# A change to a kernel

A Trainium2 kernel in Tile. Each change is traced through the code before it is run; then its result is given, and at the end why.

## The inputs

From the reference program:

~~~python
D_MODEL = 1024
BATCH = 1
SEQ = 1024
DEPTH = 2
GRID_W = 64
CTX_LEN = 256
EPS = 1e-6
N_MOD = 6
RET_HEADS = 4
RET_DK = 128
RET_DV = 128
RET_CHUNK = 128
ROPE_BASE = 10000.0
FNET_GROUPS = 4
FNET_CH = 128
DN_HEADS = 4
DN_DK = 128
DN_DV = 128
DN_CHUNK = 64
DN_CONV = 3
SGU_GROUPS = 4
SGU_CH = 128
SGU_CHUNK = 128
MOE_GROUPS = 4
MOE_EXP_PER_GROUP = 8
MOE_EXPERTS = MOE_GROUPS * MOE_EXP_PER_GROUP
MOE_TOP_K = 2
MOE_HIDDEN = 512
MOE_BLOCK = 128
RET_QK = RET_HEADS * RET_DK
RET_V = RET_HEADS * RET_DV
FNET_W = FNET_GROUPS * FNET_CH
E_K = RET_QK
E_V = 2 * RET_QK
E_G = 2 * RET_QK + RET_V
E_F = 2 * RET_QK + 2 * RET_V
EVEN_IN = E_F + FNET_W
EVEN_MIX = RET_V + FNET_W
DN_QK = DN_HEADS * DN_DK
DN_V = DN_HEADS * DN_DV
SGU_W = SGU_GROUPS * SGU_CH
O_K = DN_QK
O_V = 2 * DN_QK
O_Z = 2 * DN_QK + DN_V
O_A = O_Z + DN_V
O_U = O_A + 4 * DN_HEADS
O_S = O_U + SGU_W
ODD_IN = O_S + SGU_W
ODD_MIX = DN_V + SGU_W
kernel_name = 'hybrid_prefix_diffusion_block'
F32 = jnp.float32
~~~

The reference program's inputs, by name, type and shape:

~~~text
x: float32 [1, 1024, 1024]
c: float32 [1, 1024]
ctx: float32 [1, 256, 1024]
c_ctx: float32 [1024]
norm1_w: float32 [2, 1024]
norm2_w: float32 [2, 1024]
ada_w: float32 [2, 1024, 6144]
ada_b: float32 [2, 6144]
even_w_in: float32 [1, 1024, 2560]
ret_decay_logit: float32 [1, 2, 4]
ret_gn_w: float32 [1, 512]
even_w_out: float32 [1, 1024, 1024]
odd_w_in: float32 [1, 1024, 3088]
dn_conv_w: float32 [1, 3, 1536]
dn_a_log: float32 [1, 2, 4]
dn_dt_bias: float32 [1, 2, 4]
dn_norm_w: float32 [1, 128]
sgu_w: float32 [1, 4, 128, 128]
sgu_b: float32 [1, 4, 128]
odd_w_out: float32 [1, 1024, 1024]
router_g_w: float32 [2, 1024, 4]
router_g_b: float32 [2, 4]
router_e_w: float32 [2, 1024, 32]
router_e_b: float32 [2, 32]
moe_w_gate: float32 [2, 32, 1024, 512]
moe_w_up: float32 [2, 32, 1024, 512]
moe_w_down: float32 [2, 32, 512, 1024]
final_norm_w: float32 [1024]
~~~

## The kernel

This version passes the check below. Parts that the changes do not touch are left out, as marked.

~~~python
import math
from contextlib import ExitStack
import numpy as np
import concourse.bass as bass
import concourse.tile as tile
from concourse import mybir
F32 = mybir.dt.float32
F32R = mybir.dt.float32r
BF16 = mybir.dt.bfloat16
F16 = mybir.dt.float16
I32 = mybir.dt.int32
AF = mybir.ActivationFunctionType
OP = mybir.AluOpType
AX = mybir.AxisListType
PSUM = bass.MemoryType.PSUM
DRAM = bass.MemoryType.DRAM
P = 128
D = 1024
KD = D // P
# ... lines 20 to 29 left out
OUTW, SLOTS, DMAM, POOLQ, THIRD = 0, ("x", "c0", "cy", "kx1", "R32"), 0, 0, 1
# ... lines 31 to 76 left out
class InOrder:
    def __init__(self, core, name, engine, keep):
        self.core, self.name, self.engine, self.keep, self.last = core, name, engine, keep, None
    def __getattr__(self, op):
        def call(*a, **k):
            r = getattr(self.engine, op)(*a, **k)
            if self.keep:
                if self.last is not None:
                    self.core.emit.after(r, self.last)
                self.last = r
            self.core.note(self.name, op, a, k)
            if LOG is not None:
# ... lines 89 to 91 left out
class Ordered:
    PLAIN = (AF.Copy, AF.Identity, AF.Square)
    def __init__(self, emit, nc):
        self.emit = emit
        names = ("tensor", "vector", "scalar", "gpsimd", "sync")
        for i, n in enumerate(names):
            setattr(self, n, InOrder(self, n, getattr(nc, n), i < 3))
        self.t = dict.fromkeys(names, 0.0)
        self.done, self.used, self.slots, self.bufs = {}, {}, {}, {}
        self.end, self.dma, self.table = 0.0, 0.0, None
    def cost(self, eng, op, out, ins, func):
# ... lines 103 to 110 left out
        if eng == "scalar":
            c = 0.02 + n / 1060
            if func is not None and func not in self.PLAIN and func != self.table:
# ... lines 114 to 117 left out
    def free(self, tag, m):
        for key, l in self.slots.items():
            if key.startswith(tag + "_"):
# ... lines 121 to 123 left out
    def note(self, eng, op, a, k):
# ... lines 125 to 129 left out
        acc = k.get("accum_out")
        ins = [x for x in aps if x is not out and x is not acc]
# ... lines 132 to 134 left out
        if out.space != DRAM and out.name not in self.done:
# ... lines 136 to 140 left out
            l.append(out.name)
        start = max(self.t[eng], ready) if eng != "gpsimd" or POOLQ else ready
        free = self.t[eng]
# ... lines 144 to 156 left out
        if acc is not None:
# ... lines 158 to 162 left out
        self.gen, self.prio, self.low, self.when, self.n, self.at, self.over = gen, prio, low, when, 0, 0.0, False
        self.slots = ()
class Weave:
    def __init__(self, core):
        self.core, self.live = core, []
    def start(self, gen, prio, low=False, when=None, after=None):
        x = Part(gen, prio, low, when)
        if after is not None:
            x.at = self.core.done[after.name]
        self.live.append(x)
        self.live.sort(key=lambda x: x.prio)
        return x
    def step(self, x):
# ... lines 176 to 178 left out
        x.at, x.slots = self.core.end, ()
        if y is self:
# ... lines 181 to 184 left out
        elif y is not None:
# ... lines 186 to 189 left out
    def able(self, x):
        return x.when is None or x.when()
# ... lines 192 to 212 left out
    def finish(self, *xs):
        self.until(lambda: all(x.over for x in xs))
# ... lines 215 to 220 left out
class Emit:
# ... lines 222 to 234 left out
    def rsqrt_steps(self, pool, x, n, name, scale=1.0, eps=EPS):
        v = self.nc.vector
        xe = pool.tile([P, n], F32, name=name + "_x", tag=name + "_x")
        xh = pool.tile([P, n], F32, name=name + "_h", tag=name + "_h")
        y = pool.tile([P, n], F32, name=name + "_y", tag=name + "_y")
        s = xe
        v.tensor_scalar(out=xe, in0=x, scalar1=scale, scalar2=eps, op0=OP.mult, op1=OP.add)
        yield
        v.tensor_scalar(out=xh, in0=xe, scalar1=-0.5, scalar2=None, op0=OP.mult)
        v.tensor_scalar(out=s.bitcast(I32), in0=xe.bitcast(I32), scalar1=1, scalar2=None, op0=OP.logical_shift_right)
# ... lines 245 to 247 left out
        for _ in range(3):
            v.tensor_tensor(out=s, in0=y, in1=y, op=OP.mult)
            yield
            v.tensor_tensor(out=s, in0=s, in1=xh, op=OP.mult)
            yield
            v.scalar_tensor_tensor(out=y, in0=s, scalar=1.5, in1=y, op0=OP.add, op1=OP.mult)
            yield
        return y
    def after(self, inst, other):
        self.tc.add_manual_dep(inst.ins, other.ins.name, mybir.DependencyInfo(mybir.DependencyClass.NoSync, mybir.DependencyReason.DATA), reason="order")
    def split(self, pool, raw, shape, name, after=None):
        hi = pool.tile(shape, F32R, name=name + "h", tag=name + "h")
        lo = pool.tile(shape, F32R, name=name + "l", tag=name + "l")
        a = self.nc.scalar.activation(hi, raw, AF.Copy)
        b = self.nc.vector.tensor_tensor(out=lo, in0=raw, in1=hi.bitcast(F32), op=OP.subtract)
        if after:
            self.after(a, after[0])
            self.after(b, after[1])
# ... lines 266 to 277 stand in the diff
            self.cst = st.enter_context(tc.tile_pool(name="cst", bufs=1))
            self.dr = st.enter_context(tc.tile_pool(name="dr", bufs=1, space=DRAM))
            self.rt = st.enter_context(tc.tile_pool(name="rt", bufs=1))
            self.consts()
            self.ada_setup()
            self.xs = [self.t["ctx"][0, 0:128], self.t["ctx"][0, 128:256]] + [self.t["x"][0, i * 128:(i + 1) * 128] for i in range(8)]
            self.rawn = 2112
            self.tags = {"op": ("op", 2), "lg": ("lg", 1)}
            with tc.tile_pool(name="raw", bufs=4, reuse_waits="tile") as self.raw:
                self.layer0_a()
                if upto <= 1:
                    return
                self.layer0_b()
                if upto <= 2:
                    self.nc.sync.dma_start(self.dbg["x1"], self.x1_d)
                    self.nc.sync.dma_start(self.dbg["h2"], self.h2_d)
                    self.nc.sync.dma_start(self.dbg["lgt"], self.lgt)
                    return
# ... lines 296 to 301 left out
    def consts(self):
# ... lines 303 to 307 left out
        self.one = self.cst.tile([P, 1], F32, name="one1")
        nc.vector.memset(self.one, 1.0)
# ... lines 310 to 323 left out
    def ada_begin(self, c):
# ... lines 325 to 330 left out
        nc.scalar.activation(self.cs[:, :, 0:2], cc.rearrange("p a k -> p k a"), AF.Silu)
    def ada_steps(self, layer, blk, pool, ps):
        nc, t = self.nc, self.t
        box = {}
        def step(k):
            w = self.raw.tile([P, self.rawn], F32, name="raw", tag="raw")[:, 0:2048]
# ... lines 337 to 357 left out
            S, A, nw = [(self.Sc, self.Ac, self.n1c), (self.S2c, None, None), (None, self.A2c, self.n2c)][blk]
            for i in range(2):
                if S is not None:
                    nc.vector.tensor_copy(col(S[:, layer, i]), tv[:, :, 2 * blk:2 * blk + 2, i])
                if A is not None:
                    j = 2 if blk == 0 else 0
                    nc.vector.scalar_tensor_tensor(out=col(A[:, layer, i]), in0=tv[:, :, j:j + 2, i], scalar=1.0, in1=col(nw[:, layer]), op0=OP.add, op1=OP.mult)
# ... lines 365 to 369 left out
    def bcast(self, pool, src, name, bufs=None):
# ... lines 371 to 399 left out
    def modulate(self, layer, i, hT, xt):
# ... lines 401 to 403 left out
        hi, lo = [h[:, :, o:o + P] for h in hT[b]]
# ... lines 405 to 407 left out
        nc.scalar.activation(hi, xt, AF.Copy)
        nc.vector.tensor_tensor(out=lo, in0=xt, in1=hi.bitcast(F32), op=OP.subtract)
    def hT_pool(self, st, name):
        hp = st.enter_context(self.tc.tile_pool(name=name, bufs=1, reuse_waits="tile"))
        return [tuple(hp.tile([P, KD, n], F32R, name=f"{name}{x}{b}") for x in "hl") for b, (t0, n) in enumerate(BLKS)]
    def wpiece(self, pool, W, c0, n=2):
        nc = self.nc
        raw = self.raw.tile([P, self.rawn], F32, name="raw", tag="raw")[:, 0:KD * n * P].rearrange("p (k c) -> p k c", k=KD)
# ... lines 416 to 418 left out
    def layer0_a(self):
# ... lines 420 to 427 left out
        pool = lambda s, **k: s.enter_context(tc.tile_pool(reuse_waits="tile", **k))
        with ExitStack() as st:
            self.hst = ExitStack()
            h01 = pool(self.hst, name="hT", bufs=1)
            self.ada_begin(pool(st, name="ada", bufs=1))
            h2 = pool(st, name="hT2", bufs=1)
            hT = [tuple((h2 if b == 2 else h01).tile([P, KD, n], F32R, name=f"hT{x}{b}") for x in "hl") for b, (t0, n) in enumerate(BLKS)]
# ... lines 435 to 437 left out
            wsp = pool(st, name="w", bufs=3)
            sg = pool(st, name="sg", bufs=2)
            ps = pool(st, name="ips", bufs=1, space=PSUM)
            bg = []
            with ExitStack() as s2:
# ... lines 443 to 450 left out
                def wv_half(h):
                    raw = self.raw.tile([P, self.rawn], F32, name="raw", tag="raw")[:, 0:2048].rearrange("p (k c) -> p k c", k=KD)
                    nc.sync.dma_start(raw, W[:, 1024 + h * 256:1280 + h * 256].rearrange("(k p) c -> p k c", p=P))
                    c = slice(h * 256, h * 256 + 256)
# ... lines 455 to 457 left out
                for i, f in enumerate(self.ada_steps(0, 0, sg, ps)):
# ... lines 459 to 463 left out
                self.modulate(0, 0, hT, xt.pop(0))
                wv_half(1)
                xt[2] = self.norm_T(wk, ps, xload(2))
                self.modulate(0, 1, hT, xt.pop(1))
                for blk in ((0, 1), (0, 2), (1, 0), (1, 1), (1, 2)):
                    bg += self.ada_steps(*blk, sg, ps)
                for i in range(10):
                    if i + 3 < 10:
                        xt[i + 3] = self.norm_T(wk, ps, xload(i + 3))
                    if i + 2 < 10:
                        self.modulate(0, i + 2, hT, xt.pop(i + 2))
                    b, o = self.place(i)
                    acc = ps.tile([P, 512], F32, name="acc", tag="acc", bufs=4)
                    for c in (slice(0, 256), slice(256, 512)) if i == 0 else (slice(0, 512),):
                        for k in range(KD):
                            self.mm3(acc[:, c], hT[b][0][:, k, o:o + P], hT[b][1][:, k, o:o + P], wvh[:, k, c], wvl[:, k, c], k == 0, k == KD - 1)
# ... lines 480 to 482 left out
                    if i >= 5:
                        bg.pop(0)()
            self.inproj0(st, hT, W, wsp, sg, ps, bg, pool)
    def inproj0(self, st, hT, W, wsp, sg, ps, bg, pool):
        tc, nc, t = self.tc, self.nc, self.t
        rp = pool(st, name="rp", bufs=1)
        fst = ExitStack()
# ... lines 490 to 500 left out
        for g in range(4):
            ch_todo.setdefault(g + 1, []).append(lambda g=g: ch_todo.setdefault(g + 2, []).insert(0, self.fnet(g, ft[g], fp, ps, chcs, tok, tokc)))
# ... lines 503 to 507 left out
        for u, (s, b) in enumerate(units):
# ... lines 509 to 524 left out
            acc = ps.tile([P, 512], F32, name="acc", tag="acc", bufs=4)
            for k in range(KD):
                self.mm3(acc[:, 0:n], wh[:, k, :], wl[:, k, :], hT[b][0][:, k, :], hT[b][1][:, k, :], k == 0, k == KD - 1)
# ... lines 528 to 531 left out
            if bg and (b or s % 2):
                bg.pop(0)()
            if ret:
                ret.pop(0)()
            if s == 15 and b < 2:
                drain(self.load_wout(None, t["even_w_out"][0], self.wsc, [(1,), (0, 3)][b], self.wo_at))
            if b == 2:
                for f in ch_todo.pop(s, []):
# ... lines 540 to 542 left out
    def evac0(self, what, ch, b, t0, n, acc, sg, rope):
# ... lines 544 to 553 left out
        else:
            nc.scalar.activation(e[:, 0:n], acc[:, 0:n], AF.Silu if what == "g" else AF.Copy)
        nc.gpsimd.dma_start(dst[ch * P:(ch + 1) * P, t0:t0 + n], e[:, 0:n])
    def fnet(self, g, ft, fp, ps, chcs, tok, tokc):
# ... lines 558 to 571 left out
        A, S = OP.add, OP.subtract
        c = float(np.sqrt(np.float64(0.5)))
        re, im = slice(0, 128), slice(128, 256)
        tt(out=Y[:, 0:4], in0=X[:, 0:4], in1=X[:, 4:8], op=A)
        tt(out=Y[:, 4:8], in0=X[:, 0:4], in1=X[:, 4:8], op=S)
        Z = fp.tile([P, 8, 256], F32, name="fx", tag="fx")
        tt(out=Z[:, 0:2], in0=Y[:, 0:2], in1=Y[:, 2:4], op=A)
        tt(out=Z[:, 2:4], in0=Y[:, 0:2], in1=Y[:, 2:4], op=S)
        tt(out=Z[:, 4, re], in0=Y[:, 4, re], in1=Y[:, 6, im], op=A)
        tt(out=Z[:, 4, im], in0=Y[:, 4, im], in1=Y[:, 6, re], op=S)
        tt(out=Z[:, 6, re], in0=Y[:, 4, re], in1=Y[:, 6, im], op=S)
        tt(out=Z[:, 6, im], in0=Y[:, 4, im], in1=Y[:, 6, re], op=A)
        M = ac
        tt(out=M[:, 0], in0=Y[:, 5], in1=Y[:, 7], op=S)
        tt(out=M[:, 1], in0=Y[:, 5], in1=Y[:, 7], op=A)
        tt(out=Z[:, 5, re], in0=M[:, 0, re], in1=M[:, 1, im], op=A)
        tt(out=Z[:, 5, im], in0=M[:, 0, im], in1=M[:, 1, re], op=S)
        tt(out=Z[:, 7, re], in0=M[:, 1, re], in1=M[:, 0, im], op=A)
        tt(out=Z[:, 7, im], in0=M[:, 1, im], in1=M[:, 0, re], op=S)
        G = fp.tile([P, 8, 256], F32, name="fx", tag="fx")
        tt(out=G[:, 0], in0=Z[:, 0], in1=Z[:, 1], op=A)
        tt(out=G[:, 4], in0=Z[:, 0], in1=Z[:, 1], op=S)
        tt(out=G[:, 2, re], in0=Z[:, 2, re], in1=Z[:, 3, im], op=A)
        tt(out=G[:, 2, im], in0=Z[:, 2, im], in1=Z[:, 3, re], op=S)
        tt(out=G[:, 6, re], in0=Z[:, 2, re], in1=Z[:, 3, im], op=S)
        tt(out=G[:, 6, im], in0=Z[:, 2, im], in1=Z[:, 3, re], op=A)
        stt = v.scalar_tensor_tensor
        stt(out=G[:, 1], in0=Z[:, 5], scalar=c, in1=Z[:, 4], op0=OP.mult, op1=A)
        stt(out=G[:, 5], in0=Z[:, 5], scalar=-c, in1=Z[:, 4], op0=OP.mult, op1=A)
        stt(out=G[:, 3, re], in0=Z[:, 7, im], scalar=c, in1=Z[:, 6, re], op0=OP.mult, op1=A)
        stt(out=G[:, 3, im], in0=Z[:, 7, re], scalar=-c, in1=Z[:, 6, im], op0=OP.mult, op1=A)
        stt(out=G[:, 7, re], in0=Z[:, 7, im], scalar=-c, in1=Z[:, 6, re], op0=OP.mult, op1=A)
        stt(out=G[:, 7, im], in0=Z[:, 7, re], scalar=c, in1=Z[:, 6, im], op0=OP.mult, op1=A)
# ... lines 605 to 649 left out
    def ret_begin(self, ps):
        tc, nc = self.tc, self.nc
        self.b0 = ExitStack()
        b0 = self.b0.enter_context(tc.tile_pool(name="b0", bufs=1, side="right", reuse_waits="tile"))
# ... lines 654 to 656 left out
        wk = self.wk0 = self.b0.enter_context(tc.tile_pool(name="wk0", bufs=2, side="right", reuse_waits="tile"))
        order = [1, 0] + list(range(9, 1, -1))
        st = [None]
        def step(j):
# ... lines 661 to 664 left out
            self.ret_step(new, st[0], kv, 1)
            nc.gpsimd.dma_start(self.SB_d[nn], new.rearrange("p h c -> p (h c)"))
            st[0] = new
# ... lines 668 to 684 left out
    def ret_step(self, new, old, kv, d):
        if old is None:
# ... lines 687 to 690 left out
    def layer0_b(self):
        tc, nc, t = self.tc, self.nc, self.t
        pool = lambda s, **k: s.enter_context(tc.tile_pool(reuse_waits="tile", **k))
        with ExitStack() as st:
            b1 = pool(st, name="b1", bufs=1)
            wk = pool(st, name="wk", bufs=2)
            ps = pool(st, name="bps", bufs=1, space=PSUM)
            self.SF = None
            m, o = {}, {}
            for s in range(12):
# ... lines 701 to 705 left out
                if 0 < s < 11:
                    drain(self.out_rows(0, wk, 1 if s < 3 else 0))
                    x = self.outproj(0, wk, ps, s - 1, *m.pop(s - 1))
                    drain(self.out_norm(0, wk, s - 1, x))
                    o[s - 1] = x
                if s > 1:
                    drain(self.router(0, wk, ps, s - 2, o.pop(s - 2), s - 2, 1 if s < 4 else 0))
# ... lines 713 to 716 left out
    def load_wout(self, pool, W, scales, qs=(1, 0, 3, 2), at={}):
        nc = self.nc
        for q in qs:
            nh, kh = divmod(q, 2)
            raw = self.raw.tile([P, self.rawn], F32, name="raw", tag="raw")[:, 0:2048].rearrange("p (k c) -> p k c", k=4)
            nc.sync.dma_start(raw, W[kh * 512:(kh + 1) * 512, nh * 512:(nh + 1) * 512].rearrange("(k p) c -> p k c", p=P))
            yield raw,
            hi, lo = at.get(q) or [pool.tile([P, 4, 512], F32R, name=f"wo{x}{q}") for x in "hl"]
            self.wo[nh, kh] = (hi, lo)
            if scales[kh * 4] is None:
                nc.scalar.activation(hi, raw, AF.Copy)
                yield
                nc.vector.tensor_tensor(out=lo, in0=raw, in1=hi.bitcast(F32), op=OP.subtract)
                yield
            else:
                for k in range(4):
                    s = scales[kh * 4 + k]
                    nc.scalar.activation(hi[:, k], raw[:, k], AF.Copy, scale=s)
                    yield
                    nc.vector.scalar_tensor_tensor(out=lo[:, k], in0=raw[:, k], scalar=s, in1=hi[:, k].bitcast(F32), op0=OP.mult, op1=OP.subtract)
# ... lines 737 to 751 left out
    def ret_chunk(self, wk, ps, n):
# ... lines 753 to 761 left out
        for d, S in ((0, SF), (1, SB)):
            if S is not None:
# ... lines 764 to 770 left out
        for h in range(4):
            l = [(qd[:, d, h, :], S[:, h, :]) for d, S in ((0, SF), (1, SB)) if S is not None] + [(sm[:, h, :], vv[:, h, :])]
            for i, (a, b) in enumerate(l):
# ... lines 774 to 811 left out
    def outproj(self, layer, wk, ps, n, mh, ml, between=lambda: None):
# ... lines 813 to 816 left out
        for nh in range(2):
            op = ps.tile([P, 512], F32, name="op", tag=self.tags["op"][0], bufs=self.tags["op"][1])
            for i, k in enumerate((4, 5, 6, 7, 0, 1, 2, 3)):
                wh, wl = self.wo[nh, k // 4]
                self.mm3(op, mh[:, k, :], ml[:, k, :], wh[:, k % 4, :], wl[:, k % 4, :], i == 0, i == KD - 1, between)
            c = slice(nh * 512, nh * 512 + 512)
# ... lines 823 to 840 left out
    def router(self, layer, wk, ps, i, x, n, which):
# ... lines 842 to 854 left out
        xT = wk.tile([P, KD, P], F32, name="h2T", tag="h2T", bufs=1)
        for half in range(2):
# ... lines 857 to 859 left out
            nc.scalar.activation(xT[:, half * 4:half * 4 + 4], tp, AF.Copy)
# ... lines 861 to 863 left out
        for k in range(KD):
            nc.tensor.matmul(lg, lhsT=xT[:, k, :], rhs=self.wra[:, k, :], start=(k == 0), stop=(k == KD - 1))
        v.scalar_tensor_tensor(out=self.lgt[:, i, :], in0=lg, scalar=self.rn.pop(n), in1=self.rk, op0=OP.mult, op1=OP.add)
    def chunk_T(self, pool, src, n, tag, bufs=None):
# ... lines 868 to 870 left out
    def flat(self, pool, src, tag, bufs=None):
# ... lines 872 to 874 left out
    def route_begin(self, layer, t0):
        nc, t = self.nc, self.t
        rt = self.rt
        NT = 10 - t0
        f = lambda n, *sh, dt=F32: rt.tile([P, *sh], dt, name=n, tag=n)
        self.lgt, self.tokg, self.key, self.gx8 = f("lgt", NT, 36), f("tokg", NT, 2, 2), f("key", 2, NT), f("rank", 2, NT)
        self.lsum, self.crun, self.cnt = f("lsum", 64), f("crun", 32), f("cnt", 32)
        self.sidx, self.gidx, self.desc = f("sidx", 32, dt=I32), f("gidx", 32, dt=I32), f("desc", 8)
# ... lines 883 to 888 left out
    def route_part(self, ps, a, n, tag):
# ... lines 890 to 892 left out
        NT = self.lgt.shape[1]
        last = a + n == NT
        tl = slice(a, a + n)
        scr = self.raw.tile([P, self.rawn], F32, name="raw", tag="raw")
        at = [0]
# ... lines 898 to 914 left out
        def first_max(x, k, ds):
# ... lines 916 to 918 left out
            tt(out=e, in0=e, in1=bc(ds[:, None, :], n, k), op=OP.mult)
            red(out=r, in_=e, op=OP.max, axis=AX.X)
            tt(out=o, in0=bc(ds[:, None, :], n, k), in1=bc(r[:, :, None], n, k), op=OP.is_equal)
# ... lines 922 to 936 left out
        for o in (o1, o2):
            f = sm(n, 4, 8)
            tt(out=f, in0=bc(og[:, :, :, None], n, 4, 8), in1=bc(o[:, :, None, :], n, 4, 8), op=OP.mult)
            oh.append(f.rearrange("p n g e -> p n (g e)"))
# ... lines 941 to 955 left out
        if last:
# ... lines 957 to 962 left out
        Bs = [sm(P) for _ in range(2 if n == 1 else 3)]
# ... lines 964 to 972 left out
        def add(col):
            c = slice(col, col + 32)
            if a == 0:
                v.tensor_copy(self.lsum[:, c], ls[:, c])
            else:
                tt(out=self.lsum[:, c], in0=ls[:, c], in1=self.lsum[:, c], op=OP.add)
# ... lines 979 to 981 left out
        if last:
            self.route_dve = self.slot_index(self.rt, self.lsum[:, 0:32], self.sidx, self.gidx, 32)
# ... lines 984 to 1004 left out
    def route_end(self, wk, xp, ps):
        nc = self.nc
        v = nc.vector
        NT = self.lgt.shape[1]
# ... lines 1009 to 1011 left out
        def sm(*sh, dt=F32):
            n[0] += 1
            return xp.tile([P, *sh], dt, name=f"v{n[0]}")
        self.ovi, self.ovl, self.osi, self.ogi = sm(32, dt=I32), sm(2, 20), sm(20, dt=I32), sm(20, dt=I32)
# ... lines 1016 to 1052 left out
        v.memset(self.ovl, 0.0)
        g = NT // 2
        ind = sm(g, 2, 20)
        for q in range(4):
# ... lines 1057 to 1066 left out
            tt(out=self.ovl, in0=ls, in1=self.ovl, op=OP.add)
        self.slot_index(xp, self.ovl[:, 0], self.osi, self.ogi, 20)
    def slot_index(self, w, lf, sidx, gidx, n):
# ... lines 1070 to 1073 left out
        v.tensor_copy(sidx, e)
        return v.tensor_scalar(out=gidx, in0=sidx, scalar1=1, scalar2=None, op0=OP.arith_shift_right)
    def moe(self, layer, t0, tail=None):
        tc, nc, t = self.tc, self.nc, self.t
        v = nc.vector
        NT = 10 - t0
# ... lines 1080 to 1083 left out
        with ExitStack() as st:
            pool = lambda **k: st.enter_context(tc.tile_pool(reuse_waits="tile", **k))
# ... lines 1086 to 1090 left out
            xp = pool(name="xp", bufs=1)
            ps = pool(name="mps", bufs=1, space=PSUM)
            NX = 3
            xe = []
            for i in range(NX):
                xe.append(xp.tile([P, D], F32, name=f"xe{i}"))
                nc.gpsimd.memset(xe[i], 0.0)
            nw = [0]
            def load(src):
                nw[0] += 1
                if nw[0] <= NW:
                    w = mw.tile([P, 2048], F32, name="mx", tag="mx", bufs=NW)
                elif nw[0] % 3:
                    w = self.raw.tile([P, self.rawn], F32, name="raw", tag="raw")[:, 0:2048]
                else:
                    w = mw.tile([P, 2048], F32, name="mw", tag="mw")
                w = w.rearrange("p (k c) -> p k c", k=4)
                nc.sync.dma_start(w, src.rearrange("o (k p) c -> p (o k) c", p=P))
                return w
            def gather(x, idx):
                nc.gpsimd.indirect_dma_start(out=x, out_offset=None, in_=h2, in_offset=bass.IndirectOffsetOnAxis(ap=idx, axis=0),
                                             bounds_check=h2.shape[0] - 1, oob_is_err=False)
            def scatter(y, idx):
                nc.gpsimd.indirect_dma_start(out=self.y2_d, out_offset=bass.IndirectOffsetOnAxis(ap=idx, axis=0), in_=y, in_offset=None,
                                             bounds_check=2 * NR - 1, oob_is_err=False)
            def halves(e):
                r = [W[e, h * 512:(h + 1) * 512, :] for W in (WG, WU) for h in range(2)]
                return r + [WD[e, :, h * 512:(h + 1) * 512] for h in range(2)]
            head = [(self.route_act, self.route_dve)] * 6
            def parts(w):
                for k in range(0, 4, 2):
# ... lines 1122 to 1131 stand in the diff
                        nc.tensor.transpose(tp[:, k, :], x[:, (h * 4 + k) * P:(h * 4 + k + 1) * P], self.ident)
# ... lines 1133 to 1148 stand in the diff
                v.tensor_tensor(out=a, in0=a, in1=u, op=OP.mult)
                return a
            def act_T(a):
                tp = ps.tile([P, 4, P], F32, name="at", tag="tp", bufs=2)
                for k in range(4):
                    nc.tensor.transpose(tp[:, k, :], a[:, k * P:(k + 1) * P], self.ident)
                return self.split(wk, tp, [P, 4, P], "aT")
            def down(aT, w, gate):
                y = wk.tile([P, D], F32, name="ye", tag="ye", bufs=NY)
# ... lines 1158 to 1174 stand in the diff
                return act(*acc), w[4:]
            def second(e, a, w):
                y = down(act_T(a), w, self.lsum[:, 32 + e:33 + e])
                scatter(y, self.sidx[:, e:e + 1])
            gather(xe[0], self.gidx[:, 0:1])
            cur = first(0)
            over = self.route_end(wk, xp, ps)
# ... lines 1182 to 1219 stand in the diff
            with tc.For_i(4, nov, 1) as j:
                v.scalar_tensor_tensor(out=sel, in0=self.iota[:, None, 0:20].to_broadcast([P, 2, 20]), scalar=jc, in1=self.ovl, op0=OP.is_equal, op1=OP.mult)
                v.tensor_reduce(out=one, in_=sel, op=OP.add, axis=AX.X)
# ... lines 1223 to 1229 stand in the diff
    def layer1_ws(self):
        nc = self.nc
        W = self.t["odd_w_in"][0]
        self.ws = []
        for cols in ([(2576, 264)], [(2840, 248), (2048, 16)]):
            raw = self.raw.tile([P, 2112], F32, name="raw", tag="raw")
            r3 = raw.rearrange("p (k c) -> p k c", k=KD)
            o = 0
            for c0, m in cols:
                nc.sync.dma_start(r3[:, :, o:o + m], W[:, c0:c0 + m].rearrange("(k p) c -> p k c", p=P))
                o += m
            hi, lo = [self.wring.tile([P, 2112], F32R, name="wr" + x, tag="raw") for x in "hl"]
            self.after(nc.scalar.activation(hi, raw, AF.Copy), self.moe_act)
            nc.vector.tensor_tensor(out=lo, in0=raw, in1=hi.bitcast(F32), op=OP.subtract)
            self.ws.append([w.rearrange("p (k c) -> p k c", k=KD) for w in (hi, lo)])
    def layer1(self):
        tc, nc, t = self.tc, self.nc, self.t
# ... lines 1247 to 1261 left out
        pool = lambda s, **k: s.enter_context(tc.tile_pool(reuse_waits="tile", **k))
        self.tags = {"op": ("acc", 2), "lg": ("x", 3)}
        with ExitStack() as s1:
            h12 = pool(s1, name="hU", bufs=1)
            h0st, ckst = ExitStack(), ExitStack()
            h0 = pool(h0st, name="hU0", bufs=1, side="right")
            hT = [tuple((h12 if b else h0).tile([P, KD, n], F32R, name=f"hU{x}{b}") for x in "hl") for b, (t0, n) in enumerate(BLKS)]
# ... lines 1269 to 1271 left out
            with ExitStack() as st:
                raw = pool(st, name="raw1", bufs=2)
                cp = pool(st, name="cp1", bufs=1)
                sg = pool(st, name="sg1", bufs=2)
                self.abt = cp.tile([P, 10, 16], F32, name="abt")
                self.smv = cp.tile([P, 8, 4, 2], F32, name="smv")
                s2 = ExitStack()
                rest = self.boundary(pool(s2, name="nx1", bufs=2), sg, ps, hT)
                self.inproj1(hT, raw, cp, sg, ps, pool, h0st, ckst, wo_at, rest, s2)
# ... lines 1281 to 1285 left out
    def out0(self, b1, wk, ps, wo_at):
# ... lines 1287 to 1291 left out
        for i in range(10):
# ... lines 1293 to 1295 left out
            if 0 < i < 9:
                n = ORDER1[i - 1]
                drain(self.out_rows(1, wk, 0))
                hh[i - 1] = self.outproj(1, wk, ps, n, *self.mm.pop(i - 1))
                drain(self.out_norm(1, wk, n, hh[i - 1]))
            if i > 1:
                drain(self.router(1, wk, ps, i - 2, hh.pop(i - 2), ORDER1[i - 2], 0))
                if i - 2 in (2, 5, 7):
                    drain(self.route_part(ps, *{2: (0, 3, "c0"), 5: (3, 3, "c0"), 7: (6, 2, "c0")}[i - 2]))
    def out1(self, b1, wk, ps, wo_at):
# ... lines 1306 to 1311 left out
        for i in range(8):
            n = ORDER1[i]
            wv.until(lambda: i in self.mm and all(x.over for x in self.routers[:max(0, i - 2)]))
            wv.finish(rows, *w[:2 if i == 0 else 4])
            self.outing = i
            x = self.outproj(1, wk, ps, n, *self.mm.pop(i), wv.pump)
            for l, g in ((self.norms, self.out_norm(1, wk, n, x)), (self.routers, self.router(1, wk, ps, i, x, n, 0))):
                l.append(wv.start(g, 2, when=lambda y=l[-1:]: all(z.over for z in y), after=x))
            if i in (2, 5, 7):
                part = self.route_part(ps, *{2: (0, 3, "c0"), 5: (3, 3, "c0"), 7: (6, 2, "c0")}[i])
                last = wv.start(part, 3, when=lambda y=self.routers[-1]: y.over)
        wv.finish(last, *self.norms)
    def delta_chain(self, ck, ps, d, order):
        S = ck.tile([P, 4, P], F32, name=f"S{d}", bufs=1)
        for j, n in enumerate(order):
# ... lines 1327 to 1329 left out
    def boundary(self, wk, sg, ps, hT):
        nc = self.nc = Ordered(self, self.tc.nc)
        at = list(range(2, 10)) + [0, 1]
        ld, xs = {}, {}
        bn = iter(())
        for i in range(-LEAD, 10):
# ... lines 1336 to 1344 left out
            if 3 <= i + 3 < 10:
                xs[i + 3] = self.combine(at[i + 3], *ld.pop(i + 3))
# ... lines 1347 to 1351 left out
            for _ in bn:
                pass
            if 0 <= i + 3 < 3:
                xs[i + 3] = self.combine(at[i + 3], *ld.pop(i + 3))
            next(gen, 0)
            if 0 <= i + 1 < 10:
                for _ in self.norm_in(ps, at[i + 1], xn, hT):
# ... lines 1359 to 1367 left out
        for _ in bn:
# ... lines 1369 to 1392 left out
    def norm_in(self, ps, i, xn, hT):
# ... lines 1394 to 1396 left out
        hi, lo = [h[:, :, o:o + P] for h in hT[b]]
        xt = xn.rearrange("p (k c) -> p k c", k=KD)
        for half in range(2):
# ... lines 1400 to 1405 left out
            s = slice(half * 4, half * 4 + 4)
            nc.scalar.activation(hi[:, s], xt[:, s], AF.Copy)
            nc.vector.tensor_tensor(out=lo[:, s], in0=xt[:, s], in1=hi[:, s].bitcast(F32), op=OP.subtract)
            yield
    def inproj_s(self, sg, ps, i, hT):
# ... lines 1411 to 1413 left out
        if i == 1:
            acc = ps.tile([P, 512], F32, name="acc", tag="acc", bufs=2)
            w = self.ws[1]
            for _ in range(3):
                yield
            for k in range(KD):
                self.mm3(acc[0:16, 0:256], w[0][:, k, 248:264], w[1][:, k, 248:264], hT[0][0][:, k, :], hT[0][1][:, k, :], k == 0, k == KD - 1)
# ... lines 1421 to 1429 left out
        for half, w in enumerate(self.ws):
            acc = ps.tile([P, 512], F32, name="acc", tag="acc", bufs=2)
            for k in range(KD):
                self.mm3(acc[:, 0:264], hT[b][0][:, k, o:o + P], hT[b][1][:, k, o:o + P], w[0][:, k, :], w[1][:, k, :], k == 0, k == KD - 1)
# ... lines 1434 to 1464 left out
    def inproj1(self, hT, raw, cp, sg, ps, pool, h0st, ckst, wo_at, rest, s2):
        next(rest)
# ... lines 1467 to 1472 left out
        pst, gst = ExitStack(), ExitStack()
# ... lines 1474 to 1505 left out
        def chain():
# ... lines 1507 to 1511 left out
            for d, o in enumerate((list(range(10)), [1, 0] + list(range(9, 1, -1)))):
# ... lines 1513 to 1527 left out
        next(rest)
        for x in two:
            for _ in x:
                pass
        next(rest)
        rest = wv.start(rest, 0)
        for s, b in units:
            what, ch = names[s]
            conv = {"k": 4, "v": 8, "q": 0}.get(what)
            if (s, b) == (0, 0):
                wv.finish(rest)
# ... lines 1539 to 1543 left out
                gate = wv.start(gates(), 1)
# ... lines 1545 to 1549 left out
                for i, n in enumerate(order):
                    prep.append(wv.start(self.dn_prep(pp, third if i % 3 == 2 or not THIRD else [pp], third, ps, n), 2, when=lambda i=i: ready(i)))
            if s >= 2 and THIRD and not third and gate.over:
                gst.close()
                third.append(pool(pst, name="pp3", bufs=1))
            if s in pieces:
                wv.finish(pieces[s])
# ... lines 1557 to 1560 left out
            if s >= 12 and self.co is None and all(x.over for x in (*prep, *convs.values())):
                chain()
            t0, n = BLKS[b]
            acc = ps.tile([P, 512], F32, name="acc", tag="acc", bufs=2)
            for k in range(KD):
                self.mm3(acc[:, 0:n], w[s][:, 0, k, :], w[s][:, 1, k, :], hT[b][0][:, k, :], hT[b][1][:, k, :], k == 0, k == KD - 1, wv.pump)
            if conv is None:
                e = sg.tile([P, 512], F32, name="e", tag="e")
                nc.scalar.activation(e, acc, AF.Silu if what == "z" else AF.Gelu)
                nc.gpsimd.dma_start((self.zT_d if what == "z" else self.uT_d)[ch * P:(ch + 1) * P, t0:t0 + n], e)
            else:
                wv.finish(*[x for (c, i), x in convs.items() if c < s - 1 and (i > 0) == (b > 0)])
                old = [x for (_, i), x in convs.items() if i != 1][-2:-1]
                c = convs[s, b] = wv.start(self.conv1(sg, cp, ps, what, ch, b, n, conv, cw, acc), 3, low=True, when=lambda old=old: all(x.over for x in old))
                wv.step(c)
            if s == 19:
                self.wo_parts.append(wv.start(self.load_wout(None, t["odd_w_out"][0], self.wsc, (2 - b,), wo_at), 4))
            if s == 12 and b == 1:
                sgu = wv.start(sgus(), 4)
        if self.co is None:
            wv.finish(*prep, *convs.values())
            chain()
        wv.finish(sgu)
        self.inputs = True
        if not OUTW:
            wv.finish(*self.wo_parts)
            wv.until(lambda: min(self.steps) > 6)
            first = self.dn_out(self.co, ps, 0)
            next(first)
            self.nc = tc.nc
            drain(first)
    def conv1(self, sg, cp, ps, what, ch, b, n, conv, cw, acc):
        nc = self.nc
        v = nc.vector
        L = NCTX if b == 0 else NLAT
# ... lines 1596 to 1616 left out
        nc.scalar.activation(y, y, AF.Silu)
# ... lines 1618 to 1634 left out
        for m in range(L // P):
            nc.tensor.matmul(p[:, m:m + 1], lhsT=xr[:, m * P:(m + 1) * P], rhs=self.one, start=True, stop=True)
# ... lines 1637 to 1701 left out
    def dn_decay(self, dp, order):
        nc = self.nc
        for j in range(0, 10, 2):
            l = []
            for n in order[j:j + 2]:
                for d in range(2):
# ... lines 1708 to 1710 left out
                    l.append((n, d, g))
# ... lines 1712 to 1737 left out
    def dn_prep(self, pp, p3, third, ps, n):
# ... lines 1739 to 1764 left out
        A, Al, T, U = {}, {}, {}, {}
        for d in range(2):
            A[d], Al[d], T[d], U[d] = [p3[0].tile([P, 4, P], F16, name=f"{x}16{d}", tag=f"{x}16{d}", bufs=(2 if THIRD else 2) if p3[0] is pp else 1) for x in ("A", "L", "T", "U")]
            v.tensor_tensor(out=AT[d], in0=kk, in1=AT[d], op=OP.mult)
            nc.scalar.activation(T[d], AT[d], AF.Copy, scale=4096.0)
        for d in range(2):
            v.tensor_tensor(out=A[d], in0=T[d], in1=m4(self.idm), op=OP.subtract)
            v.tensor_tensor(out=U[d], in0=A[d], in1=m4(self.lv0[:, 1 - d, :]), op=OP.mult)
# ... lines 1773 to 1775 left out
        yield U[1], ("x", 2)
        for d in range(2):
            tq = ps.tile([P, 4, P], F16, name="tq", tag="x", bufs=3)
            for h in range(4):
                self.nc.tensor.transpose(tq[:, h, :], U[d][:, h, :], self.id16)
            nc.scalar.activation(T[d], tq, AF.Copy)
        for l in range(1, 7):
# ... lines 1783 to 1785 left out
            for d in range(2):
                Tc = self.half(T[d], l, d)
                for h in range(4):
                    self.nc.tensor.matmul(blk(pq[:, d])[:, h], lhsT=A[d][:, h, :], rhs=Tc[:, h], start=True, stop=True)
# ... lines 1790 to 1793 left out
            for d in range(2):
                tu = ps.tile([P, 2, 4, 64], F32, name="tu", tag="x", bufs=3)
                pm = self.pm[l, d]
                pc, Uc = self.half(pm, l, d), self.half(U[d], l, 1 - d)
                for h in range(4):
                    self.nc.tensor.matmul(blk(tu[:, 0])[:, h], lhsT=U[d][:, h, :], rhs=pc[:, h], start=True, stop=True)
# ... lines 1800 to 1832 left out
    def dn_chunk(self, wk, ps, n, d, S, j):
# ... lines 1834 to 1843 left out
        U = self.flat(wk, self.U_d[2 * n + d], "U")
# ... lines 1845 to 1944 left out
            y = self.raw.tile([P, self.rawn], F32, name="raw", tag="raw")[:, 0:2048].rearrange("p (a d) -> p a d", a=2)
# ... lines 1946 to 1975 left out
~~~

## The check

Each version is built for the chip and then run in the instruction-level simulator with its race detector on. The run must end, and the outputs must be finite and agree with the reference within bounds. A version can fail by a data race, a semaphore race, a deadlock, NaN or inf, wrong values, a read of memory that it has not written, or a refusal by the build. The simulator fills memory that was never written with NaN and refuses most reads of bytes that still belong to an earlier tile. Tile gives a tile its slot at its first write; tiles of one tag take their slots in the order in which the code first writes them, while other ready work may be reordered; a deadlock over slots is found when the kernel is built.

## Change 1, to the kernel above

~~~diff
--- before.py
+++ after.py
@@ -266,12 +266,13 @@
         return hi, lo
     def mm3(self, ps, lh, ll, rh, rl, start, stop, between=lambda: None):
         m = self.nc.tensor.matmul
-        m(ps, lhsT=lh, rhs=rh, start=start, stop=False)
+        a = m(ps, lhsT=lh, rhs=rh, start=start, stop=False)
         between()
-        m(ps, lhsT=lh, rhs=rl, start=False, stop=False)
+        b = m(ps, lhsT=lh, rhs=rl, start=False, stop=False)
         between()
-        m(ps, lhsT=ll, rhs=rh, start=False, stop=stop)
+        c = m(ps, lhsT=ll, rhs=rh, start=False, stop=stop)
         between()
+        return a, b, c
     def run(self, upto=99):
         tc, nc = self.tc, self.nc
         with ExitStack() as st:
@@ -1122,10 +1123,9 @@
                     hi, lo = self.split(ms, w[:, k:k + 2], [P, 2, 512], "mw", head.pop() if head else None)
                     for j in range(2):
                         yield k + j, hi[:, j], lo[:, j]
-            def xT_tiles():
-                return [wk.tile([P, KD, P], F32R, name=x, tag=x) for x in ("xTh", "xTl")]
-            def rows_T(x, to=None):
-                xh, xl = to or xT_tiles()
+            def rows_T(x):
+                xh = wk.tile([P, KD, P], F32R, name="xTh", tag="xTh")
+                xl = wk.tile([P, KD, P], F32R, name="xTl", tag="xTl")
                 for h in range(2):
                     tp = ps.tile([P, 4, P], F32, name="xt", tag="tp", bufs=2)
                     for k in range(4):
@@ -1133,16 +1133,18 @@
                     nc.scalar.activation(xh[:, h * 4:h * 4 + 4], tp, AF.Copy)
                     v.tensor_tensor(out=xl[:, h * 4:h * 4 + 4], in0=tp, in1=xh[:, h * 4:h * 4 + 4].bitcast(F32), op=OP.subtract)
                 return xh, xl
+            def half_up(xT, w, nm, a=None, after=None):
+                a = a or ps.tile([P, 512], F32, name=nm, tag=nm, bufs=2)
+                for h in range(2):
+                    for k, hi, lo in parts(w[h]):
+                        q = h * 4 + k
+                        m = self.mm3(a, xT[0][:, q], xT[1][:, q], hi, lo, q == 0, q == 7)
+                        if after is not None:
+                            for x in m:
+                                self.after(x, after)
+                return a
             def gate_up(xT, w):
-                acc = []
-                for i, nm in enumerate("gu"):
-                    a = ps.tile([P, 512], F32, name=nm, tag=nm, bufs=2)
-                    for h in range(2):
-                        for k, hi, lo in parts(w[2 * i + h]):
-                            q = h * 4 + k
-                            self.mm3(a, xT[0][:, q], xT[1][:, q], hi, lo, q == 0, q == 7)
-                    acc.append(a)
-                return acc
+                return [half_up(xT, w[2 * i:2 * i + 2], nm) for i, nm in enumerate("gu")]
             def act(g, u):
                 a = wk.tile([P, 512], F32, name="act", tag="act")
                 nc.scalar.activation(a, g, AF.Silu)
@@ -1158,17 +1160,17 @@
                 for h in range(2):
                     acc = ps.tile([P, 512], F32, name="dn", tag="dn", bufs=2)
                     for k, hi, lo in parts(w[h]):
-                        self.mm3(acc, aT[0][:, k], aT[1][:, k], hi, lo, k == 0, k == 3)
+                        self.moe_mm = self.mm3(acc, aT[0][:, k], aT[1][:, k], hi, lo, k == 0, k == 3)[2]
                     self.moe_act = nc.scalar.activation(y[:, h * 512:(h + 1) * 512], acc, AF.Copy, scale=gate)
                 return y
-            todo = [s for e in range(32) for s in halves(slice(e, e + 1))]
+            todo = [s for e in range(32) for s in halves(slice(e, e + 1))][:-2]
             have = []
             def ahead(n):
                 while todo and len(have) < n:
                     have.append(load(todo.pop(0)))
             def first(e):
                 ahead(10)
-                w = [have.pop(0) for _ in range(6)]
+                w = [have.pop(0) for _ in range(6 if e < 31 else 4)]
                 if e + 1 < 32:
                     gather(xe[(e + 1) % NX], self.gidx[:, e + 1:e + 2])
                 acc = gate_up(rows_T(xe[e % NX]), w)
@@ -1182,38 +1184,58 @@
             if not tail:
                 self.final_pre(lambda: mw.tile([P, 2048], F32, name="mx", tag="mx", bufs=NW))
             for e in range(32):
-                nxt = first(e + 1) if e < 31 else rows_T(xe[32 % NX])
+                nxt = first(e + 1) if e < 31 else cur
                 if e > 0:
                     next(over, 0)
                 if e == 30:
                     gather(xe[32 % NX], self.ogi[:, 0:1])
-                second(e, *cur)
+                if e < 31:
+                    second(e, *cur)
                 cur = nxt
             if tail:
                 tail()
-            self.moe_rest(wk, xp, xe, (cur, xT_tiles()), load, halves, gather, scatter, rows_T, gate_up, act, act_T, down)
+            self.moe_rest(wk, xp, ps, xe, cur, load, halves, gather, scatter, rows_T, half_up, act, act_T, down)
             if not tail:
                 self.final(wk)
-    def moe_rest(self, wk, xp, xe, xT, load, halves, gather, scatter, rows_T, gate_up, act, act_T, down):
+    def moe_rest(self, wk, xp, ps, xe, cur, load, halves, gather, scatter, rows_T, half_up, act, act_T, down):
         tc, nc = self.tc, self.nc
         v = nc.vector
         why = "computed on the chip from counts that bound it"
         nov = nc.values_load(self.ovi[0:1, 20:21], min_val=0, max_val=20, skip_runtime_bounds_check_because=why)
-        def block(xT, j, si, gate, ahead=None, to=None):
+        a = cur[0]
+        A = [wk.tile([P, 512], F32, name="act", tag="act"), a]
+        U = [ps.tile([P, 512], F32, name="u", tag="u", bufs=2) for _ in range(2)]
+        def weights(j):
             e = nc.values_load(self.ovi[0:1, j], engines=[mybir.EngineType.SP], min_val=0, max_val=31, skip_runtime_bounds_check_because=why)
-            if ahead:
-                gather(*ahead)
-            w = [load(s) for s in halves(bass.ds(e, 1))]
-            a = act(*gate_up(xT, w))
-            if ahead:
-                rows_T(ahead[0], to)
-            scatter(down(act_T(a), w[4:], gate), si)
-        with ExitStack() as st:
-            for j in range(4):
-                st.enter_context(tc.If(nov > j))
-                c = slice(j, j + 1)
-                block(xT[j % 2], c, self.osi[:, c], self.ovl[:, 1, c], (xe[j % 2], self.ogi[:, j + 1:j + 2]) if j < 3 else None, xT[1 - j % 2])
-            st.enter_context(tc.If(nov > 4))
+            return halves(bass.ds(e, 1))
+        def up(j, x, i, *last):
+            w = out_weights(*last[:1]) if last else None
+            xT = rows_T(x)
+            s = weights(j)
+            g = half_up(xT, [load(y) for y in s[:2]], "g")
+            nc.scalar.activation(A[i], g, AF.Silu)
+            if last:
+                finish(w, *last)
+            half_up(xT, [load(y) for y in s[2:4]], "u", U[i], self.moe_mm)
+        def out_weights(j):
+            return [load(y) for y in (halves(slice(31, 32)) if j is None else weights(j))[4:]]
+        def finish(w, j, i, si, gate):
+            if j is not None:
+                v.tensor_tensor(out=A[i], in0=A[i], in1=U[i], op=OP.mult)
+            scatter(down(act_T(A[i]), w, gate), si)
+        def level(j, *last):
+            with tc.If(nov > j) as c:
+                if j < 4:
+                    if j < 3:
+                        gather(xe[j % 3], self.ogi[:, j + 1:j + 2])
+                    up(slice(j, j + 1), xe[(j + 2) % 3], j % 2, *last)
+                    level(j + 1, slice(j, j + 1), j % 2, self.osi[:, j:j + 1], self.ovl[:, 1, j:j + 1])
+                else:
+                    finish(out_weights(last[0]), *last)
+                    rest()
+            with c.Else():
+                finish(out_weights(last[0]), *last)
+        def rest():
             jc, one, sel = xp.tile([P, 1], F32, name="jc"), xp.tile([P, 2], F32, name="lfo"), xp.tile([P, 2, 20], F32, name="sel")
             si, gi = [xp.tile([P, 1], I32, name=x) for x in ("sio", "gio")]
             v.memset(jc, 4.0)
@@ -1223,7 +1245,9 @@
                 self.slot_index(wk, one[:, 0:1], si, gi, 1)
                 v.tensor_scalar(out=jc, in0=jc, scalar1=1.0, scalar2=None, op0=OP.add)
                 gather(xe[0], gi)
-                block(rows_T(xe[0], xT[0]), bass.ds(j, 1), si, one[:, 1:2])
+                up(bass.ds(j, 1), xe[0], 0)
+                finish(out_weights(bass.ds(j, 1)), bass.ds(j, 1), 0, si, one[:, 1:2])
+        level(0, None, 1, self.sidx[:, 31:32], self.lsum[:, 63:64])
     def layer1_pre(self):
         self.wst = ExitStack()
         self.wring = self.wst.enter_context(self.tc.tile_pool(name="wring", bufs=4, side="right", reuse_waits="tile"))
~~~

### Trace

1. The diff, hunk by hunk.
 - `mm3` returns its three matmul instructions.
 - `rows_T` always makes its own `xTh`/`xTl` tiles; `xT_tiles` and `to` go.
 - `half_up` takes over the inner loops of `gate_up`, with an optional target tile and an optional order edge on each matmul.
 - `down` keeps its last matmul in `self.moe_mm`.
 - `todo` loses its last two weight pieces; `first(31)` pops 4 instead of 6.
 - The main loop skips `second(31)` and the trailing `rows_T`.
 - `moe_rest` becomes recursive `If`/`Else` levels with two `act` tiles `A`, two PSUM `u` tiles `U`, and `xe` used modulo 3.
 - The loop `For_i` calls `up` and then `finish`.

2. Weight count. `todo` holds 32*6-2 = 190 pieces. The pops are 31*6 + 4 = 190, so `have` ends empty. `first(31)` gets pieces 0 to 3, and `gate_up` slices `w[0:2]` and `w[2:4]`. It returns `act(*acc), w[4:]`, an empty list that nobody indexes, because `if e < 31: second(e, *cur)` skips it. At e = 31 `nxt` is `cur`, so `cur[0]` is expert 31's finished activation.

3. Is expert 31's second half done on every path? The call is `level(0, None, 1, self.sidx[:, 31:32], self.lsum[:, 63:64])`. If nov = 0, the `Else` runs `finish(out_weights(None), None, 1, ...)`, which loads `halves(slice(31, 32))[4:]`, skips the multiply and scatters. If nov > 0, `up` does the same before its U matmuls. The product was already formed in `act`, so skipping the multiply for `j is None` is right. The gate column 32+31 = 63 matches the old call.

4. Overflow blocks by hand.
 - nov = 1: level 0 makes A[0] and U[0] of block 0; level 1 takes `Else` and finishes block 0 with `osi[:, 0:1]` and `ovl[:, 1, 0:1]`.
 - nov = 3: levels 0, 1, 2 fill indices 0, 1, 0. Each finishes the previous index within its `up`, before the U matmuls; level 3's `Else` finishes block 2 on index 0.
 - nov = 6: level 3 fills index 1, level 4 finishes it, and `rest` runs j = 4, 5 on index 0, each finished within its trip.
 Level 2 overwrites A[0] only after level 1 or its own predecessor has finished block 0: the finish of block 0 is in level 1's `up`. Every block finishes once.

5. Gathered rows. The gather at e = 30 puts block 0 into xe[2], last read for expert 29. Level 0 reads xe[(0+2)%3] = xe[2] and gathers block 1 into xe[0]. Level 1 reads xe[0] and gathers block 2 into xe[1]; level 2 reads xe[1] and gathers block 3 into xe[2]; level 3 reads xe[2] and gathers nothing. Expert 31 used xe[1], already read. Each index matches its writer, and the gather target differs from the tile being read.

6. Are `A` and `U` read before a write? A[1] is written by `first(31)`. A[0] gets its Silu in level 0's `If`, and its readers are nested in that branch. U[0] is written at level 0, U[1] at level 1, and both begin with q == 0, so `start` is set. The multiply in `finish` reads U[i] only when j is not None, thus inside the enclosing branch. Level 0's `Else` touches only A[1]. This closes. The multiply has one PSUM input, U[i], with A[i] in SBUF, within the rule of the Trainium skill's PSUM page that a VectorE instruction takes at most one tensor from PSUM.

7. Slots of `act` and `u`. The `wk` pool line is left out. The old code, though, held two live `xTh` tiles of default tag depth at once: `xT[j % 2]` is read again by a later block while `xT[1 - j % 2]` is filled. That needs a depth of 2, and `act` has the same default. A[1] holds one slot, and A[0] takes the one released when `act_T` of expert 30 has read it, which precedes `moe_rest`. No later code calls `act`. `u` has bufs=2: both earlier tiles end with `act` of experts 30 and 31, and only U[0] and U[1] follow, since `a = a or ps.tile(...)` takes U.

8. Can the weight order deadlock? `out_weights` loads before the g pieces, but the splits come in the order g, out, u. In `ms` the hi split tiles share one tag and the lo split tiles another, so an out split cannot claim a slot before the g splits do. The g pieces must therefore not wait for an out piece's buffer.
 Loads continue at 191. At level 0: out 191 raw, 192 (192 % 3 = 0) `mw`; g 193 and 194 raw; u 195 `mw`, 196 raw. Before the finish, raw holds three of its 4 slots and `mw` one. The second `mw` tile is u's 195, which at most waits for 192, read in `finish` before u. Level 1 is 197 to 202, the same residues; level 3 ends at 214. Level 4 loads 215 and 216, `rest` loads 217 to 222 in g, u, out order. No cycle appears even with a single `mw` buffer. Each `Else` loads two pieces and reads them at once.

9. Do the order edges form a cycle? In `up` with `last`, each U matmul follows the last down matmul. That one needs A[1-i], U[1-i] and out weights, none made by the current U matmuls. The split order g, out, u agrees. Both ends are TensorE instructions of the same `If` body, so a NoSync edge states an order on one queue.
 In `rest`, `up` has no `last`, so `self.moe_mm` is level 4's down matmul, traced just before in the enclosing `If`. The edge goes from a loop body back to an earlier outer instruction. While tracing the loop once, `finish` replaces `moe_mm` only after the U matmuls, so no edge points forward. How the builder treats a manual edge across a loop boundary is not printed; the direction is at least the one program order has.

10. PSUM. The tags are g, u, dn and tp, each two banks: 8 banks, as before. `U[i]` is read by VectorE while g matmuls run in other banks. SBUF gets no new tag; `A[0]` and the `xT` tiles use existing tags.

11. Control flow and registers. `with c.Else()` directly follows its `If` at each level, the nested level being wholly inside. `weights(j)` loads the expert register inside the branch that uses it, and `out_weights(last[0])` loads it again in the next branch, so no register value of one branch is needed in another. `ovi` is indexed only for blocks below nov. The scalar `e` serves SP loads only, matching `engines=[SP]`.

12. Loop `rest`. Each trip writes `one`, `si`, `gi`, gathers xe[0], then `up(..., 0)` writes A[0] and U[0], then `finish` reads them with `one[:, 1:2]` and `si`. xe[0] was last read at level 1. A[0] and U[0] of the outer blocks were consumed at level 3, where block 2 (index 0) is finished, so overwriting is safe.

13. `tail()` now runs before expert 31's down part. The printed candidate, `layer1_ws`, uses `self.moe_act`, set by expert 30, and its raw tiles are read without needing `y2_d`. What `tail` is otherwise is left out; its raw tiles precede loads 191 onward in order and do not need their results.

14. Weighing. Counts, indices, branch coverage, slots and edges all hold. The riskiest new access is the read of A[i] and U[i] in a nested `If` or `Else`, closed by `up(slice(j, j + 1), xe[(j + 2) % 3], j % 2, *last)` standing before `level(j + 1, ...)` in the same branch. The remaining doubt is how the builder handles the edge into the loop and slots across `Else`. A pass is forecast.

Verdict before the run: it passes the check (chance of passing: 77 in 100).

### Result

The version passed the check.

## Why change 1 passed

A near version deadlocked:

~~~text
DeadlockException: Deadlock detected!
Tile raw_11597 (needed by I-11574, BassTileConditionalBlock from kernel.py::1225) is waiting for a slot of tag 'raw' (without tag= or offset=, a tile's tag is its name) of pool 'raw' (bufs=4); only 1 of that tag's slots is held (by raw_11216), but this control-flow block can't start until as many are free as its body uses.
If the tiles on a line above must be live at the same time, raise bufs= for their tag or give some of them another tag.
  line 1994, in kernel: with tile.TileContext(nc) as tc:
~~~

From that version to this one:

~~~diff
--- before.py
+++ after.py
@@ -1164,5 +1164,5 @@
                     self.moe_act = nc.scalar.activation(y[:, h * 512:(h + 1) * 512], acc, AF.Copy, scale=gate)
                 return y
-            todo = [s for e in range(32) for s in halves(slice(e, e + 1))]
+            todo = [s for e in range(32) for s in halves(slice(e, e + 1))][:-2]
             have = []
             def ahead(n):
@@ -1171,5 +1171,5 @@
             def first(e):
                 ahead(10)
-                w = [have.pop(0) for _ in range(6)]
+                w = [have.pop(0) for _ in range(6 if e < 31 else 4)]
                 if e + 1 < 32:
                     gather(xe[(e + 1) % NX], self.gidx[:, e + 1:e + 2])
@@ -1203,5 +1203,5 @@
         why = "computed on the chip from counts that bound it"
         nov = nc.values_load(self.ovi[0:1, 20:21], min_val=0, max_val=20, skip_runtime_bounds_check_because=why)
-        a, wd = cur
+        a = cur[0]
         A = [wk.tile([P, 512], F32, name="act", tag="act"), a]
         U = [ps.tile([P, 512], F32, name="u", tag="u", bufs=2) for _ in range(2)]
@@ -1209,15 +1209,17 @@
             e = nc.values_load(self.ovi[0:1, j], engines=[mybir.EngineType.SP], min_val=0, max_val=31, skip_runtime_bounds_check_because=why)
             return halves(bass.ds(e, 1))
-        def up(j, x, i, gap=lambda: None):
+        def up(j, x, i, *last):
+            w = out_weights(*last[:1]) if last else None
             xT = rows_T(x)
             s = weights(j)
-            w = [load(y) for y in s[:2]]
-            g = half_up(xT, w, "g")
+            g = half_up(xT, [load(y) for y in s[:2]], "g")
             nc.scalar.activation(A[i], g, AF.Silu)
-            gap()
+            if last:
+                finish(w, *last)
             half_up(xT, [load(y) for y in s[2:4]], "u", U[i], self.moe_mm)
-        def finish(j, i, w, si, gate):
-            if w is None:
-                w = [load(y) for y in weights(j)[4:]]
+        def out_weights(j):
+            return [load(y) for y in (halves(slice(31, 32)) if j is None else weights(j))[4:]]
+        def finish(w, j, i, si, gate):
+            if j is not None:
                 v.tensor_tensor(out=A[i], in0=A[i], in1=U[i], op=OP.mult)
             scatter(down(act_T(A[i]), w, gate), si)
@@ -1227,11 +1229,11 @@
                     if j < 3:
                         gather(xe[j % 3], self.ogi[:, j + 1:j + 2])
-                    up(slice(j, j + 1), xe[(j + 2) % 3], j % 2, lambda: finish(*last))
-                    level(j + 1, slice(j, j + 1), j % 2, None, self.osi[:, j:j + 1], self.ovl[:, 1, j:j + 1])
+                    up(slice(j, j + 1), xe[(j + 2) % 3], j % 2, *last)
+                    level(j + 1, slice(j, j + 1), j % 2, self.osi[:, j:j + 1], self.ovl[:, 1, j:j + 1])
                 else:
-                    finish(*last)
+                    finish(out_weights(last[0]), *last)
                     rest()
             with c.Else():
-                finish(*last)
+                finish(out_weights(last[0]), *last)
         def rest():
             jc, one, sel = xp.tile([P, 1], F32, name="jc"), xp.tile([P, 2], F32, name="lfo"), xp.tile([P, 2, 20], F32, name="sel")
@@ -1245,6 +1247,6 @@
                 gather(xe[0], gi)
                 up(bass.ds(j, 1), xe[0], 0)
-                finish(bass.ds(j, 1), 0, None, si, one[:, 1:2])
-        level(0, None, 1, wd, self.sidx[:, 31:32], self.lsum[:, 63:64])
+                finish(out_weights(bass.ds(j, 1)), bass.ds(j, 1), 0, si, one[:, 1:2])
+        level(0, None, 1, self.sidx[:, 31:32], self.lsum[:, 63:64])
     def layer1_pre(self):
         self.wst = ExitStack()
~~~

The easiest place to break is the slots of `raw` at the boundary of `with tc.If(nov > j) as c:`. The message states the rule: a control-flow block "can't start until as many are free as its body uses". The pool has 4 slots.

In the near version `todo` had 192 pieces and `first(31)` popped six. Expert 31's last two pieces were therefore loaded before the block, while `finish(*last)` read them through `wd` inside it. By `elif nw[0] % 3`, piece 191 goes to `raw` and piece 192 to `mw`. That fits exactly one held slot, `raw_11216`, likely piece 191. Its readers stood in level 0's body and its `Else`, and the block that waited, likely the nested one of level 1, found only three slots free.

The passing version cuts the list with `[:-2]`, pops four for expert 31, and loads through `out_weights` inside each branch that reads. Loads 1 to 190 are all split before the block. The same holds deeper: `up` splits its six pieces before `level(j + 1, ...)`, and the previous block's down weights are loaded in whichever branch runs.

`A[1]` still crosses the first boundary. `A[0]` and both `U` tiles are first written inside the body, so it does ask for `act` and `u` slots, but the earlier `u` tiles and expert 30's `act` tile have their last reads before the block, as step 7 counts.

On a chip. No chip run of this version is shown, and a pass in the simulator leaves that open.

The trace in hindsight. The forecast was right, but the deciding risk was only partly closed. Step 2 counts 190 loads and an empty `have`, and step 3 puts expert 31's weights inside the branches; together these clear the block. Step 8 tests slot waits load by load, without the rule that a whole block waits for its slots, and step 14 ranks `A[i]` and `U[i]` as the riskiest access instead. Recounted: 31*6+4 = 190; 191 and 192 fall to `raw` and `mw`; level 3 ends at 214; `xe` indices 2, 0, 1, 2. Step 7's depth of `wk` is an inference, and step 13 rests on left-out lines. The pass settles, for build and simulator, step 9's edge into the loop and step 14's slots across `Else`.

To carry over. When work is moved into nested Tile `If`s, list every tile loaded before the outer block and read inside it but not in the nested block, and check that its tag still leaves as many slots as the nested body uses; otherwise load it inside each branch that reads it, or raise `bufs=` as the message says.
